# A change to a kernel

A Trainium2 kernel in Tile. Each change is traced through the code before it is run; then its result is given, and at the end why.

## The inputs

From the reference program:

~~~python
D_MODEL = 1024
BATCH = 1
SEQ = 1024
DEPTH = 1
GRID_W = 64
CTX_LEN = 256
SSD_EXPAND = 2
D_INNER = SSD_EXPAND * D_MODEL
SSD_HEADDIM = 64
SSD_HEADS = D_INNER // SSD_HEADDIM
SSD_GROUPS = 4
SSD_STATE = 128
SSD_CONV = 5
SSD_CHUNK = 128
D_BC = SSD_GROUPS * SSD_STATE
D_XBC = D_INNER + 2 * D_BC
POOL_WINDOWS = (2, 4, 8, 16)
POOL_WIDTH = D_MODEL
POOL_GROUPS = len(POOL_WINDOWS)
POOL_GROUP_DIM = POOL_WIDTH // POOL_GROUPS
IN_SPLITS = (D_INNER, D_INNER + D_XBC, D_INNER + D_XBC + 2 * SSD_HEADS,
             D_INNER + D_XBC + 2 * SSD_HEADS + POOL_WIDTH)
IN_COLS = IN_SPLITS[-1] + 2 * D_MODEL
MOE_GROUPS = 4
MOE_EXPERTS_PER_GROUP = 8
MOE_EXPERTS = MOE_GROUPS * MOE_EXPERTS_PER_GROUP
MOE_TOP_K = 2
D_EXPERT = 512
MOE_BLOCK = 256
DEEPNORM_ALPHA = (2.0 * DEPTH) ** 0.25
DEEPNORM_BETA = (8.0 * DEPTH) ** -0.25
NORM_EPS = 1e-5
kernel_name = 'hybrid_ssd_pool_hmoe_prefix_dit'
~~~

The reference program's inputs, by name, type and shape:

~~~text
x: float32 [1, 1024, 1024]
c: float32 [1, 1024]
ctx: float32 [1, 256, 1024]
c_ctx: float32 [1024]
w_ada: float32 [1, 1024, 6144]
b_ada: float32 [1, 6144]
w_in: float32 [1, 1024, 8256]
b_gate: float32 [1, 2048]
conv_w: float32 [1, 5, 3072]
conv_b: float32 [1, 3072]
dt_bias: float32 [1, 2, 32]
a_log: float32 [1, 2, 32]
d_skip: float32 [1, 32]
ssd_norm_g: float32 [1, 2048]
pool_w: float32 [1, 4, 256, 256]
pool_scale: float32 [1, 1024]
w_branch_a: float32 [1, 2048, 1024]
w_branch_b: float32 [1, 1024, 1024]
w_out: float32 [1, 1024, 1024]
ln1_g: float32 [1, 1024]
ln1_b: float32 [1, 1024]
ln2_g: float32 [1, 1024]
ln2_b: float32 [1, 1024]
w_router_group: float32 [1, 1024, 4]
b_router_group: float32 [1, 4]
w_router_expert: float32 [1, 4, 1024, 8]
b_router_expert: float32 [1, 4, 8]
w_expert_gate: float32 [1, 32, 1024, 512]
w_expert_up: float32 [1, 32, 1024, 512]
w_expert_down: float32 [1, 32, 512, 1024]
~~~

## The kernel

This version passes the check below. Parts that the changes do not touch are left out, as marked.

~~~python
import math
from contextlib import ExitStack
import numpy as np
import concourse.bacc as bacc
import concourse.bass as bass
import concourse.tile as tile
from concourse import mybir
from concourse.bass_utils import run_bass_kernel_spmd
F32 = mybir.dt.float32
F32R = mybir.dt.float32r
I32 = mybir.dt.int32
AF = mybir.ActivationFunctionType
OP = mybir.AluOpType
AX = mybir.AxisListType
PSUM = bass.MemoryType.PSUM
DRAM = bass.MemoryType.DRAM
P = 128
D = 1024
KD = D // P
L = 1024
LC = 256
NT = L // P
NCT = LC // P
GW = 64
GR = L // GW
DI = 2048
NH = 32
NU = DI // P
NG = 4
UPG = NU // NG
# ... lines 31 to 38 left out
NEG_BIG = -1.0e30
FIXED = (29, 30, 31)
FIX_CAP = 32
FIX_BASE = {e: i * FIX_CAP for i, e in enumerate(FIXED)}
NR = NE - len(FIXED)
N256, N192, N128, N64, N32 = 1, 4, 8, 12, 4
assert N256 + N192 + N128 + N64 + N32 == NR
# ... lines 46 to 50 left out
def _plan():
    row0 = ROW0
    r = 0
    kinds = {"D": [], "E": [], "S": [], "P": [], "Q": []}
    while r < NR:
        ne = max(1, P // CAPS[r])
        n = -(-CAPS[r] // P)
        k = "D" if CAPS[r] == 256 else "E" if CAPS[r] == 192 else {1: "S", 2: "P", 4: "Q"}[ne]
        kinds[k].append((r, row0, n, ne, k == "E"))
        row0 += n * P
        r += ne
    for c in SEQ:
        ORDER.append(kinds[c].pop(0))
    assert not any(kinds.values())
    return row0
NSTAT = _plan()
NOV = 24
NBLK = NSTAT // P + NOV
NXE = 4
RCT_N = 352
SLOT = 2048
NSA, NSB = 2, 14
NSP = 5
# ... lines 74 to 81 stand in the diff
BP_LOW = [(9, "l"), (9, "h"), (8, "l"), (8, "h"), (7, "l"), (7, "h"), (6, "l")]
BP_MID = [(i, m) for i in range(4) for m in "hl"]
BP_HIGH = [(6, "h"), (5, "l"), (5, "h"), (4, "l"), (4, "h")]
NBW = 2
LAG = 5
XE_AT = 14
NL = 3
N_GA = (14, 15)
ZDV = (1, 2)
SSD_DB = 2
WO_B, WO_A = (3, 7), (2, 5)
POOL_SEQ = (2, 3, 6, 7, 4, 5, 0, 1)
TAIL_P, TAIL_G = (2, 4, 5, 6), (0, 1, 2, 3, 4, 5, 6)
HP = 300
PS_BUFS = {"mm": 4, "tr": 1, "st": 1, "py": 2}
SM_C = 0
# ... lines 98 to 101 left out
SM_DS = SM_G + 16
SM_BG = SM_DS + 16
SM_PS = SM_BG + 16
# ... lines 105 to 107 left out
C_ID, C_PRE, C_SUF, C_SSUF, C_SPRE, C_ONE = range(6)
def emit(tc, ins, out, dbg=None, stop=99):
    nc = tc.nc
    es = ExitStack()
    with es:
        _emit(tc, nc, es, ins, out, dbg or (lambda *a: None), stop)
def bcast_rows(ap2d, n=P):
    return bass.AP(tensor=ap2d.tensor, offset=ap2d.offset, ap=[[0, n]] + [list(x) for x in ap2d.ap])
def _emit(tc, nc, es, ins, out, dbg, stop):
    V, S, G, T, Q = nc.vector, nc.scalar, nc.gpsimd, nc.tensor, nc.sync
    def pool(name, bufs=1, side=None):
        return tc.tile_pool(name=name, bufs=bufs, side=side, reuse_waits="tile")
    const = es.enter_context(tc.tile_pool(name="const", bufs=1))
    dram = es.enter_context(tc.tile_pool(name="dram", bufs=1, space=DRAM))
    psum = es.enter_context(tc.tile_pool(name="psum", bufs=1, space=PSUM))
    def bank(tag, dtype=F32):
        return psum.tile([P, 512], dtype, name=tag, bufs=PS_BUFS[tag])
    def quad(tag):
        return bank(tag).rearrange("p (a b) -> p a b", a=4)
    sm = const.tile([P, SM_N], F32, name="sm")
    Q.dma_start(sm, ins["sm"])
    cst = const.tile([P, 6, P], F32, name="cst")
    ident = cst[:, C_ID, :]
    ones = cst[:, C_ONE, :]
    eps_c = const.tile([P, 1], F32, name="eps_c")
    G.memset(eps_c, EPS)
    def smc(i, n=1):
        return sm[:, i:i + n]
    sr_d = dram.tile([64, L], F32, name="sr_d")
    yz_d = dram.tile([NU, P, L], F32, name="yz_d")
    yp_d = dram.tile([KD, P, L], F32, name="yp_d")
    mod_d = dram.tile([1, 4 * D], F32, name="mod_d")
    r0_d = dram.tile([L, D], F32, name="r0_d")
    h2_d = dram.tile([L, D], F32, name="h2_d")
    y2_d = dram.tile([2 * L, D], F32, name="y2_d")
    ga_d = dram.tile([2 * KD, P, L], F32, name="ga_d")
    def split(hi, lo, src, dve=False):
        if dve:
            V.tensor_copy(hi, src)
        else:
            S.activation(hi, src, AF.Copy)
        V.tensor_sub(lo, src, hi.bitcast(F32))
    def mm3(ps, lh, ll, rh, rl, start, stop, **kw):
        T.matmul(ps, lh, rh, start=start, stop=False, **kw)
        T.matmul(ps, lh, rl, start=False, stop=False, **kw)
        return T.matmul(ps, ll, rh, start=False, stop=stop, **kw)
# ... lines 154 to 159 stand in the diff
    hl = hpool.tile([P, KD, L], F32R, name="hl")
    ch = hpool.tile([P, KD, LC], F32R, name="ch")
    cl = hpool.tile([P, KD, LC], F32R, name="cl")
    tmx = hpool.tile([P, 2, NT, 64], F32, name="tmx")
    gst = hpool.tile([P, NT, 64], F32, name="gst")
    wtc = hpool.tile([P, NCT, 64], F32, name="wtc")
    cs = hpool.tile([P, KD, 32], F32, name="cs")
    wpool = mx.enter_context(pool("wpool"))
    def load_block(src):
        raw = wpool.tile([P, KD, P], F32, name="wraw", bufs=NWR)
        Q.dma_start(raw.rearrange("p k c -> p (k c)"), src)
        hi = wpool.tile([P, KD, P], F32R, name="whi", bufs=2)
        lo = wpool.tile([P, KD, P], F32R, name="wlo", bufs=2)
        with tc.high_priority(offset=HP):
            split(hi, lo, raw)
        return hi, lo
    w_blk = ins["w_blk"]
    def block_mm(hi, lo):
        res = []
        for q in range(2):
            ps = bank("mm")
            for k in range(KD):
                mm3(ps, hi[:, k, :], lo[:, k, :], hh[:, k, q * 512:(q + 1) * 512],
                    hl[:, k, q * 512:(q + 1) * 512], k == 0, k == KD - 1)
            res.append(ps)
        return res
    def block_mm_ctx(hi, lo):
        ps = bank("mm")
        for k in range(KD):
            mm3(ps[:, :LC], hi[:, k, :], lo[:, k, :], ch[:, k, :], cl[:, k, :], k == 0, k == KD - 1)
        return ps
    def ada_mm(ps, wa, k, n, start, stop):
        for q in range(n):
            T.matmul(ps[32 * q:32 * q + 32], cs[:, k, :], wa[:, q * 512:(q + 1) * 512], start=start, stop=stop)
    p1x = ExitStack()
    p1 = p1x.enter_context(pool("p1"))
    def t8(shape, name, dtype=F32):
        return p1.tile([P] + shape, dtype, name=name, tag="b8", bufs=NB8)
    def t5(shape, name, dtype=F32):
        return p1.tile([P] + shape, dtype, name=name, tag="b5", bufs=NB5)
    def t4(shape, name, dtype=F32):
        return p1.tile([P] + shape, dtype, name=name, tag="b4", bufs=NB4)
    def t2(shape, name, dtype=F32):
# ... lines 203 to 208 stand in the diff
        Q.dma_start(wa, ins["w_ada"][k * P:(k + 1) * P, 0:2 * D])
        if k == 0:
            Q.dma_start(cst, ins["cst"])
        ada_mm(pada, wa, k, 4, k == 0, k == KD - 1)
    hi, lo = load_block(ins["w_dt"])
    xts = []
    for t in range(NT + NCT):
        xt = (t5 if t in T5_XT else t4)([D], "xt")
        src = ins["x"][t * P:(t + 1) * P] if t < NT else ins["ctx"][(t - NT) * P:(t - NT + 1) * P]
        Q.dma_start(xt, src)
        xts.append(xt)
    mrow = t2([512], "mrow")
    V.tensor_copy(mrow, pada)
    mod = p1.tile([P, 4, 4, 2], F32, name="mod")
    pt = quad("tr")
    for i in range(4):
        T.transpose(pt[:, i], mrow[:, i * P:(i + 1) * P], ident)
    V.tensor_tensor(mod, pt.rearrange("p i (q r) -> p q i r", r=32)[:, :, :, 0:2],
                    smc(SM_BADA, 16).rearrange("p (q i) -> p q i", q=4).unsqueeze(3).to_broadcast([P, 4, 4, 2]),
# ... lines 228 to 230 left out
    dbg("mod", mod)
    V.tensor_scalar(smc(SM_CW, 24 * (KCONV + 1)), smc(SM_CW, 24 * (KCONV + 1)), 0.5, None, op0=OP.mult)
    V.tensor_scalar(smc(SM_BG, 24), smc(SM_BG, 24), 0.5, None, op0=OP.mult)
    LT = L + LC
    NTT = NT + NCT
    nh = [0]
    def to_h(grp, k):
        j, dh, dl, o = (0, hh, hl, grp[0] * P) if grp[0] < NT else (1, ch, cl, 0)
        w = len(grp) * P
        pt = quad("mm")
        for i, t in enumerate(grp):
            T.transpose(pt[:, i, :], xts[t][:, k * P:(k + 1) * P], ident)
        hf = t2([512], "hf")
        pv = pt.rearrange("p a b -> p (a b)")[:, :w]
        if nh[0] % 3 == 2:
            S.activation(hf[:, :w], pv, AF.Identity, scale=mod[:, 8 + k, j:j + 1], bias=mod[:, k, j:j + 1])
        else:
            V.tensor_scalar(hf[:, :w], pv, mod[:, 8 + k, j:j + 1], mod[:, k, j:j + 1], op0=OP.mult, op1=OP.add)
        S.activation(dh[:, k, o:o + w], hf[:, :w], AF.Copy)
        (V if nh[0] % 3 == 1 else G).tensor_tensor(dl[:, k, o:o + w], hf[:, :w], dh[:, k, o:o + w].bitcast(F32),
                                                   op=OP.subtract)
        nh[0] += 1
    pd = [bank("py"), bank("py"), bank("st")]
# ... lines 254 to 256 left out
    for q in range(2):
        for k in range(KD):
            mm3(pd[q], hi[:, k, :], lo[:, k, :], hh[:, k, q * 512:(q + 1) * 512], hl[:, k, q * 512:(q + 1) * 512],
                k == 0, k == KD - 1)
            to_h(grps[q + 1], k)
    for k in range(KD):
        mm3(pd[2][:, :LC], hi[:, k, :], lo[:, k, :], ch[:, k, :], cl[:, k, :], k == 0, k == KD - 1)
    dbg("hh", hh.bitcast(F32)); dbg("hl", hl.bitcast(F32))
    dbg("ch", ch.bitcast(F32)); dbg("cl", cl.bitcast(F32))
    xr = t5([LT], "xr")
    for q, ps in enumerate(pd):
        w = 512 if q < 2 else LC
        S.activation(xr[:, q * 512:q * 512 + w], ps[:, :w], AF.Identity, bias=smc(SM_DTB))
    def dt_chain():
        neg_a = p1.tile([P, 1], F32, name="neg_a")
        S.activation(neg_a, smc(SM_AL), AF.Exp)
# ... lines 273 to 275 left out
        S.activation(u, u, AF.Exp, scale=-1.0)
        w1 = t5([LT], "w1")
        V.tensor_scalar(w1, u, 1.0, None, op0=OP.add)
# ... lines 279 to 282 left out
        V.tensor_tensor(u, u, w1, op=OP.mult)
        V.tensor_tensor(ln, ln, u, op=OP.subtract)
        V.scalar_tensor_tensor(ln, xr, 0.0, ln, op0=OP.max, op1=OP.add)
# ... lines 286 to 308 left out
        def sums(which, ctx=False):
            ps = bank("st").rearrange("p (c h) -> p c h", h=64)
            for dr in range(2):
                sl = slice(dr * 32, dr * 32 + 32)
# ... lines 313 to 324 left out
        ps = sums((C_SSUF, C_SPRE), ctx=True)
        V.tensor_tensor(wtc, tm[:, NT:, 64:], ps[:, 0:NCT], op=OP.add)
        S.activation(wtc, wtc, AF.Exp)
        ps = sums((C_PRE, C_SUF))
        V.tensor_tensor(tmx[:, 0], tm[:, 0:NT, 64:], ps, op=OP.subtract)
        ps = sums((C_SSUF, C_SPRE))
        V.tensor_tensor(tmx[:, 1], tm[:, 0:NT, 64:], ps, op=OP.add)
        S.activation(tmx[:, 1], tmx[:, 1], AF.Exp)
        ps = sums((C_ONE, C_ONE))
        S.activation(gst[:, :, 0:32], ps[:, :, 0:32], AF.Exp)
        for c in range(NT):
            S.activation(gst[:, c, 32:], ps[:, NT - 1 - c, 32:], AF.Exp)
    dts = {}
    invs = {}
    def pool_block(b, ps):
# ... lines 340 to 343 left out
        if b % 2 == 0:
            invs[g] = t4([L], "inv")
            Q.dma_start(invs[g], bcast_rows(ins["inv"][g]))
        inv = invs[g]
        G.memset(ub[:, 0:hw], 0.0)
        G.memset(ub[:, hw + GR:hw + GR + hw], 0.0)
        for q in range(2):
            S.activation(ub[:, hw + 8 * q:hw + 8 * q + 8].rearrange("p r w -> p (r w)"), ps[q], AF.Copy)
        a = ub
        n = GR + kw
        st = 1
        while 2 * st < kw:
            n -= st
            bb = t8([GR + 16, GW], "us")
            G.tensor_tensor(bb[:, 0:n], a[:, 0:n], a[:, st:st + n], op=OP.add)
            a = bb
            st *= 2
        uc = t5([GR, GW + 16], "uc")
        G.memset(uc[:, :, 0:hw], 0.0)
        G.memset(uc[:, :, hw + GW:hw + GW + hw], 0.0)
        (G if kw <= 4 else V).tensor_tensor(uc[:, :, hw:hw + GW], a[:, 0:GR], a[:, st:st + GR], op=OP.add)
        a = uc
        n = GW + kw
        st = 1
        while st < kw:
            n -= st
            bb = t5([GR, GW + 16], "ud")
            V.tensor_tensor(bb[:, :, 0:n], a[:, :, 0:n], a[:, :, st:st + n], op=OP.add)
            a = bb
            st *= 2
        df = t4([L], "df")
# ... lines 375 to 377 left out
        dh = t4([L], "dh", F32R)
        dl = t4([L], "dl", F32R)
        split(dh, dl, df)
        dts[b] = (dh, dl)
    def pool_mix(g):
        raw = t2([2, 256], "pwr")
        Q.dma_start(raw, ins["pool_w"][g].rearrange("(k p) d -> p k d", p=P))
        phi = t2([2, 256], "phi", F32R)
        plo = t2([2, 256], "plo", F32R)
        split(phi, plo, raw)
        for m in range(2):
            for q in range(2):
                pq = bank("py")
                sl = slice(q * 512, q * 512 + 512)
                for k in range(2):
                    xh, xl = dts[2 * g + k]
                    mm3(pq, phi[:, k, m * P:(m + 1) * P], plo[:, k, m * P:(m + 1) * P], xh[:, sl],
                        xl[:, sl], k == 0, k == 1)
# ... lines 396 to 401 stand in the diff
            pool_mix(POOL_SEQ[n - 1] // 2)
# ... lines 403 to 408 stand in the diff
        mx.close()
# ... lines 410 to 416 stand in the diff
        x0 = CO if ctx else 0
        n = x0 + L
        raw = sp.tile([P, CO + L + 4], F32, name="craw", bufs=1)
        G.memset(raw[:, 0:2], 0.0)
# ... lines 421 to 594 stand in the diff
    if stop <= 3:
        return
    kept = es.enter_context(pool("kept"))
    wk = kept.tile([P, 2, NT], F32, name="wk")
    xidx = kept.tile([P, NBLK], I32, name="xidx")
    yidx = kept.tile([P, NBLK], I32, name="yidx")
    xfix = kept.tile([P, 1], I32, name="xfix")
    tab = kept.tile([1, 64 + 1], I32, name="tab")
    m5 = kept.tile([P, D], F32, name="m5")
    def row(pool_, src, name, tag=None):
        t = pool_.tile([P, D], F32, name=name, tag=tag or name, bufs=1)
        Q.dma_start(t, bcast_rows(src))
        return t
    mg = ExitStack()
    mpool = mg.enter_context(pool("mpool"))
    NQ = 2
    TQ = L // NQ
# ... lines 612 to 614 left out
    m2 = mpool.tile([P, D], F32, name="m2")
    def load_wo(n, k0, k1, new):
        sl = slice(n * 512, (n + 1) * 512)
        for k in range(k0, k1, 2):
            raw = new().rearrange("p k c -> p (k c)").rearrange("p (k c) -> p k c", k=2)
            Q.dma_start(raw, ins["w_out"][k * P:(k + 2) * P, sl].rearrange("(k p) c -> p k c", p=P))
            G.tensor_tensor(raw, raw, m2[:, sl].unsqueeze(1).to_broadcast([P, 2, 512]), op=OP.mult)
            split(woh[n][:, k:k + 2], wol[n][:, k:k + 2], raw)
    with pool("b_sb", side="right") as bp:
        zt = {}
        for i, m in BP_LOW:
            zt[i, m] = bp.tile([P, 2, TQ], F32R, name="z%s%d" % (m, i))
        zraws = [bp.tile([P, 2, TQ], F32, name="zraw%d" % i) for i in range(2)]
        braws = [bp.tile([P, KD, P], F32, name="braw%d" % i) for i in range(NBRAW)]
        for i, m in BP_MID + BP_HIGH:
            zt[i, m] = bp.tile([P, 2, TQ], F32R, name="z%s%d" % (m, i))
        def ring(tiles):
            tiles.append(tiles.pop(0))
            return tiles[-1]
        def wpair(src):
            raw = ring(braws)
            Q.dma_start(raw.rearrange("p k c -> p (k c)"), src)
            hi = bp.tile([P, KD, P], F32R, name="bhi", bufs=NBW)
            lo = bp.tile([P, KD, P], F32R, name="blo", bufs=NBW)
# ... lines 639 to 644 stand in the diff
            zs = {}
            def load_z(src, u0, key):
                raw = ring(zraws)
                ld = Q.dma_start(raw, src[u0:u0 + 2, :, sl].rearrange("u p t -> p u t"))
                i = nz[0] % NZ
                nz[0] += 1
                zh, zl = zt[i, "h"], zt[i, "l"]
                split(zh, zl, raw, nz[0] in ZDV)
                zs[key + u0 // 2] = (zh, zl)
                return ld
            def products(ps, src, n0, nk):
                hi, lo = wpair(src)
                for k in range(KD):
                    zh, zl = zs[(n0 + k) // 2]
                    last = mm3(ps, hi[:, k, :], lo[:, k, :], zh[:, k % 2], zl[:, k % 2],
                               n0 % NU + k == 0, n0 % NU + k == nk - 1)
                return last
            def gates(db):
                gt = bp.tile([P, TQ], F32, name="gt", bufs=2)
                Q.dma_start(gt, ga_d[db, :, sl])
                return gt
            for u0 in range(0, KD, 2):
                load_z(yp_d, u0, NU // 2)
            for db in range(KD):
                pb = bank("mm")
                last = products(pb, ins["wb_blk"][db], NU, KD)
                gt = gates(KD + db)
# ... lines 672 to 682 stand in the diff
                        T.matmul(ps, ones, ssq[:, sl], start=True, stop=True)
                    V.tensor_scalar(ssq[:, sl], ps, 4.0 / DI, 16.0 * EPS, op0=OP.mult, op1=OP.add)
                    S.activation(ssq[:, sl], ssq[:, sl], AF.Sqrt)
                    V.reciprocal(ssq[:, sl], ssq[:, sl])
                if q == NQ - 1 and db in WO_B:
                    load_wo(0, 2 * WO_B.index(db), 2 * WO_B.index(db) + 2, lambda: ring(braws))
# ... lines 689 to 695 stand in the diff
                V.tensor_tensor(ms[q][:, db], ms[q][:, db], gt, op=OP.add)
                if q == NQ - 1 and db in WO_A:
                    k = 2 * (len(WO_B) + WO_A.index(db))
                    load_wo(0, k, k + 2, lambda: ring(braws))
    kp.close()
    def stats(pool_, r):
        st = pool_.tile([P, 2, V.BN_STATS_DIM], F32, name="bst", bufs=2)
        for n in range(2):
            V.bn_stats(st[:, n], r[n])
        ag = pool_.tile([P, V.BN_AGGR_DIM], F32, name="bag", bufs=2)
        V.bn_aggr(ag, st)
        rs = pool_.tile([P, 1], F32, name="brs", bufs=2)
        S.activation(rs, ag[:, 1:2], AF.Sqrt, bias=eps_c)
        V.reciprocal(rs, rs)
        return ag, rs
    ewa = es.enter_context(pool("ewa", side="right"))
    rg = ExitStack()
    gp = rg.enter_context(pool("gp", side="right"))
    r0g = row(gp, ins["ln"][0], "r0g")
    r0b = row(gp, ins["ln"][1], "r0b")
    lgt = gp.tile([P, NT, 36], F32, name="lgt")
    G2 = row(gp, mod_d[0, 2 * D:3 * D], "G2")
    B2 = row(gp, mod_d[0, D:2 * D], "B2")
    mhl = [[gp.tile([P, KD, P], F32R, name=n) for n in ("mh0", "ml0")]]
    ct = gp.tile([P, RCT_N], F32, name="rct")
    Q.dma_start(ct, ins["rct"])
    wr = gp.tile([P, KD, 36], F32, name="wr")
    Q.dma_start(wr, ins["w_r"].rearrange("(k p) e -> p k e", p=P))
    br = gp.tile([P, 36], F32, name="br")
    Q.dma_start(br, bcast_rows(ins["b_r"][0]))
# ... lines 726 to 731 left out
    G.memset(bsum[:, 0], 0.0)
    pos = bank("tr")[:, 0:NT * NE].rearrange("p (t e) -> p t e", e=NE)
    NF = len(FIXED)
    assert FIXED == tuple(range(NE - NF, NE)) and NF * FIX_CAP <= P
    pidf = bank("mm")[:, 0:4]
    ohhf = gp.tile([P, NT, 2, 4], F32R, name="ohhf")
    G.memset(ohhf.bitcast(F32), 0.0)
    def b2(a, n):
        return a.unsqueeze(2).to_broadcast([a.shape[0], a.shape[1], n])
    def b1_(a, n):
        return a.unsqueeze(1).to_broadcast([a.shape[0], n, a.shape[1]])
    def choose(t):
        def tl(shape, name):
            return gp.tile([P] + shape, F32, name=name, bufs=2)
        def first(src, vmax, iota, name):
            w = tl([src.shape[1]], name)
            V.scalar_tensor_tensor(w, src, vmax, iota, op0=OP.is_lt, op1=OP.add)
# ... lines 749 to 755 left out
        V.tensor_reduce(gmax, lg, axis=AX.X, op=OP.max)
        gi = first(lg, gmax, io4, "g")
        msk = tl([4], "msk")
        V.tensor_scalar(msk, io4, gi, NEG_BIG, op0=OP.not_equal, op1=OP.mult)
        lem = tl([NE], "lem")
        V.tensor_tensor(lem.rearrange("p (g e) -> p g e", g=4), le.rearrange("p (g e) -> p g e", g=4),
                        msk.unsqueeze(2).to_broadcast([P, 4, 8]), op=OP.add)
        V.tensor_reduce(v1, lem, axis=AX.X, op=OP.max)
        i1 = first(lem, v1, io32, "e1")
        V.tensor_scalar(o1, io32, i1, None, op0=OP.is_equal)
        V.scalar_tensor_tensor(lem, o1, 3.0 * NEG_BIG, lem, op0=OP.mult, op1=OP.add)
        V.tensor_reduce(v2, lem, axis=AX.X, op=OP.max)
        i2 = first(lem, v2, io32, "e2")
        A = gp.tile([P, NE], F32, name="A", bufs=LAG + 1)
        V.tensor_scalar(o2, io32, i2, None, op0=OP.is_equal)
        V.tensor_tensor(A, o1, o2, op=OP.add)
# ... lines 772 to 774 left out
    def place(t, A):
# ... lines 776 to 781 left out
        V.tensor_scalar(okf, pf, float(FIX_CAP), None, op0=OP.is_lt)
        pb = tl([NF], "pb")
        V.tensor_tensor(pb, pf, ct[:, 341:341 + NF], op=OP.add)
        of = tl([2, NF], "of")
# ... lines 786 to 790 left out
        V.tensor_reduce(lv, lp, axis=AX.X, op=OP.add)
        lo = lv[:, 0]
        V.tensor_copy(ohhf[:, t, :, 0], lv[:, 1])
        ohlf = gp.tile([P, 2, P], F32R, name="ohlf", bufs=1)
        last = V.tensor_tensor(ohlf, b1_(iop, 2), b2(lo, P), op=OP.is_equal)
# ... lines 796 to 798 left out
    def weights():
        S.activation(ge, ge, AF.Exp)
        pg = kept.tile([P, NT], F32, name="pg")
        V.tensor_reduce(pg, ge, axis=AX.X, op=OP.add)
# ... lines 803 to 809 left out
    with pool("o_sb") as op_:
# ... lines 811 to 813 left out
        b1 = op_.tile([P, D], F32, name="b1", tag="hx", bufs=2)
        V.tensor_scalar(G2, G2, 1.0, None, op0=OP.add)
        V.tensor_tensor(b1, r0b, G2, op=OP.mult)
        V.tensor_tensor(B2, B2, b1, op=OP.add)
        V.tensor_tensor(G2, G2, r0g, op=OP.mult)
# ... lines 819 to 821 left out
        for kk in range(2):
# ... lines 823 to 830 left out
        for kk in range(2):
# ... lines 832 to 840 left out
        V.tensor_scalar(r0g, r0g, ALPHA, None, op0=OP.mult)
        V.tensor_scalar(r0b, r0b, ALPHA, None, op0=OP.mult)
        def begin(t):
# ... lines 844 to 846 left out
            if t == 1:
                mhl.append([op_.tile([P, KD, P], F32R, name=n) for n in ("mh1", "ml1")])
            if t == 2 and NL == 3:
                mhl.append([op_.tile([P, KD, P], F32R, name=n, tag="wor", bufs=2) for n in ("mh2", "ml2")])
# ... lines 851 to 854 left out
        def wout(r, mh, ml, n, hi_first=False):
            sl = slice(n * 512, (n + 1) * 512)
# ... lines 857 to 935 left out
    PER = SLOT // 512
    NSTEP = 2 * KD + 2 * KE
    def load_w(evs):
        ne = len(evs)
        kc = PER // ne
        res = []
        for i0 in range(0, NSTEP, kc):
            w = wslot([ne, kc, 512])
            f = slice(i0 % PER * 512, (i0 % PER + kc) * 512)
            for i, ev in enumerate(evs):
                if isinstance(ev, int):
                    src = ins["w_e"][ev, i0 // PER, :, f]
                else:
                    src = ins["w_e"][bass.ds(ev, 1), i0 // PER, :, f].rearrange("a p f -> p (a f)")
                dst = w[:, i].rearrange("p k f -> p (k f)")
# ... lines 951 to 972 left out
    with pool("gq", side="right") as gq:
# ... lines 974 to 986 left out
        for w, src in late:
# ... lines 988 to 991 left out
        pc = bank("st")
# ... lines 993 to 1000 left out
        V.tensor_scalar(kr, kr, kc, None, op0=OP.is_gt)
        rk = tl([1], "rk", NE)
        V.tensor_reduce(rk, kr, axis=AX.X, op=OP.add)
        V.scalar_tensor_tensor(rk, fixed, 64.0, rk, op0=OP.mult, op1=OP.add)
# ... lines 1005 to 1014 left out
        V.tensor_tensor(rem, cc, cap, op=OP.subtract)
# ... lines 1016 to 1018 left out
        V.tensor_reduce(nb, nbx, axis=AX.X, op=OP.add)
# ... lines 1020 to 1029 left out
        T.matmul(rows, ones[e32], dg, start=True, stop=True)
# ... lines 1031 to 1036 left out
        V.tensor_tensor(sl_, sl_, pos, op=OP.add)
        V.tensor_tensor(o12, o12, sl_.unsqueeze(1).to_broadcast([P, 2, NT, NE]), op=OP.mult)
# ... lines 1039 to 1061 left out
        V.tensor_tensor(ovs, ovs, nb, op=OP.add)
        V.scalar_tensor_tensor(oh[:, 1], ct[e32, 0:NE], ovs, oh[:, 1], op0=OP.is_lt, op1=OP.mult)
        pt = bank("py")[0:1, 0:65]
# ... lines 1065 to 1073 left out
    for n, shape, bufs in (("ey", [D], 2), ("eh", [DE], 1), ("ehh", [4, P], 2), ("ehl", [4, P], 2), ("xh", [KD, P], 2),
                           ("xl", [KD, P], 2)):
        ep.tile([P] + shape, F32, name=n, bufs=bufs)
    def split_w(w, i):
        hi = ep.tile([P, 512], F32R, name="sh", bufs=NSP)
        lo = ep.tile([P, 512], F32R, name="sl", bufs=NSP)
        S.activation(hi, w, AF.Copy)
        V.tensor_tensor(lo, w, hi.bitcast(F32), op=OP.subtract)
        return hi, lo
    scat = []
    def block(idx, w, ne, W=P):
        exact = ne > 1
        R = ne * W
        H = P // 2
        xs = []
# ... lines 1089 to 1106 left out
        def product(pss, s0, ls, nk):
            tiles, kc = w
            for k in range(nk):
# ... lines 1110 to 1114 left out
                else:
                    hi, lo = split_w(wt[:, 0], k)
# ... lines 1117 to 1132 left out
        hs = []
        for pg, pu, y, (_, _, half) in zip(*pgu, ys, idx):
            h = ep.tile([P, DE], F32, name="eh", bufs=1)
            n = H if half else R
            if half:
                pg, pu = folded(y[0:H, 0:512], pg), folded(y[0:H, 512:], pu)
# ... lines 1139 to 1152 left out
        for n in range(2):
            pss = [bank("py") for _ in idx]
            product(pss, 2 * KD + n * KE, hs, KE)
            sl = slice(n * 512, (n + 1) * 512)
# ... lines 1157 to 1188 left out
    pys = {}
# ... lines 1190 to 1210 left out
    pys = {}
    for i, t in enumerate(TAIL_P):
        pys[t] = [bank(b) for b in (("mm", "mm"), ("mm", "mm"), ("py", "py"), ("tr", "st"))[i]]
# ... lines 1214 to 1216 left out
    for t in range(NT):
        x1 = r0t[t]
        y = ys[t]
        if t in TAIL_P:
            i = TAIL_P.index(t)
            src = pys[t]
# ... lines 1223 to 1226 left out
        else:
            for k in range(2):
                V.scalar_tensor_tensor(x1, y[:, k], wk[:, k, t:t + 1], x1, op0=OP.mult, op1=OP.add)
            src = [x1[:, 0:512], x1[:, 512:]]
# ... lines 1231 to 1239 left out
def layouts(x, c, ctx, c_ctx, w_ada, b_ada, w_in, b_gate, conv_w, conv_b, dt_bias, a_log, d_skip,
# ... lines 1241 to 1262 left out
    cst = np.stack([j == i, j <= i, j >= i, j > i, j < i, j >= 0 * i], axis=1).astype(f)
# ... lines 1264 to 1277 left out
    key = np.where(isfix, NEG_BIG, 31 - e)
# ... lines 1279 to 1295 left out
    def blocks(m, kt):
# ... lines 1297 to 1332 left out
~~~

## The check

Each version is built for the chip and then run in the instruction-level simulator with its race detector on. The run must end, and the outputs must be finite and agree with the reference within bounds. A version can fail by a data race, a semaphore race, a deadlock, NaN or inf, wrong values, a read of memory that it has not written, or a refusal by the build. The simulator fills memory that was never written with NaN and refuses most reads of bytes that still belong to an earlier tile. Tile gives a tile its slot at its first write; tiles of one tag take their slots in the order in which the code first writes them, while other ready work may be reordered; a deadlock over slots is found when the kernel is built.

## Change 1, to the kernel above

~~~diff
--- before.py
+++ after.py
@@ -74,8 +74,11 @@
 NB8, NB5, NB4, NB2 = 4, 5, 6, 5
 T5_XT = (2, 3, 4, 5)
 NWR = 1
-NCTB, NBTOK, NST, NRB, NK2 = 1, 1, 2, 2, 9
-GSH = 2
+NRB, NES, NK2 = 2, 4, 6
+AT_OLD = {"ctx": 2, "x0": 4, "x1": 6, "cst": 9, "s0": 14, "s1": 20, "s2": 26, "s3": 30}
+AT_NEW = {"bt": 8, "b0": 10, "b1": 12, "ctx": 14, "x0": 16, "x1": 18, "cst": 21, "s0": 25, "s1": 29, "s2": 33, "s3": 37,
+          "c0": 40, "c1": 43}
+G_POOL, G_TAIL = 6, 2
 NZ = 10
 NRR = 4
 NBRAW = 3
@@ -154,6 +157,7 @@
     kp = ExitStack()
     keep = kp.enter_context(pool("keep", side="right"))
     ssq = keep.tile([P, L], F32, name="ssq")
+    csk = keep.tile([P, KD], F32, name="csk")
     mx = ExitStack()
     hpool = mx.enter_context(pool("hpool"))
     hh = hpool.tile([P, KD, L], F32R, name="hh")
@@ -203,6 +207,7 @@
         return p1.tile([P] + shape, dtype, name=name, tag="b2", bufs=NB2)
     G.memset(cs, 0.0)
     S.activation(cs[:, :, 0:2], smc(SM_C, 16).rearrange("p (k c) -> p k c", c=2), AF.Silu)
+    V.tensor_copy(csk, cs[:, :, 0])
     pada = bank("py")
     for k in range(KD):
         wa = t8([2 * D], "wa")
@@ -396,6 +401,13 @@
                 yf = t2([512], "yf")
                 S.activation(yf, pq, AF.Copy, scale=smc(SM_PS + 2 * g + m))
                 Q.dma_start(yp_d[2 * g + m, :, sl], yf)
+    def gate(b, new):
+        hi, lo = load_block(w_blk[48 + b])
+        pg = block_mm(hi, lo)
+        for q in range(2):
+            gg = new([512], "gg")
+            S.activation(gg, pg[q], AF.Tanh, bias=smc(SM_BG + b), scale=0.5)
+            (Q if b < NU - G_TAIL else G).dma_start(ga_d[b, :, q * 512:(q + 1) * 512], gg)
     for n, b in enumerate(POOL_SEQ):
         ps = block_mm(*load_block(w_blk[40 + b]))
         if n and n % 2 == 0:
@@ -403,6 +415,8 @@
         pool_block(b, ps)
         if n == 0:
             dt_chain()
+        if n < G_POOL:
+            gate(n, t2)
     pool_mix(POOL_SEQ[-1] // 2)
     p1x.close()
     if stop <= 2:
@@ -410,7 +424,10 @@
         return
     spx = ExitStack()
     sp = spx.enter_context(pool("sp"))
+    order = ExitStack()
+    order.enter_context(tc.manual_schedule(engines={T.engine, Q.engine}))
     CO = LC + 4
+    gv = gst.rearrange("p c (d h) -> p c d h", d=2)
     def k2(shape, name, dtype=F32):
         return sp.tile([P] + shape, dtype, name=name, tag="k2", bufs=NK2)
     def conv(ps_list, b, name, ctx):
@@ -421,174 +438,241 @@
         G.memset(raw[:, n + 2:n + 4], 0.0)
         if ctx:
             G.memset(raw[:, LC + 2:LC + 6], 0.0)
-            S.activation(raw[:, 2:2 + LC], ps_list[2][:, :LC], AF.Copy)
         for q in range(2):
             S.activation(raw[:, x0 + 2 + q * 512:x0 + 514 + q * 512], ps_list[q], AF.Copy)
-        o = sp.tile([P, CO + L if ctx else L], F32, name=name, tag={"bT": "xs"}.get(name, name),
-                    bufs={"xT": 2, "bT": 1, "cT": NCTB}[name])
+        if ctx:
+            S.activation(raw[:, 2:2 + LC], ps_list[2][:, :LC], AF.Copy)
+        o = sp.tile([P, CO + L if ctx else L], F32, name=name, bufs=2 if name == "xT" else 1)
         S.activation(o, raw[:, 0:n], AF.Identity, scale=smc(SM_CW + b * KCONV), bias=smc(SM_CB + b))
         for j in range(1, KCONV):
             V.scalar_tensor_tensor(o, raw[:, j:j + n], smc(SM_CW + b * KCONV + j), o, op0=OP.mult, op1=OP.add)
         S.activation(raw[:, 0:n], o, AF.Tanh)
         V.scalar_tensor_tensor(o, raw[:, 0:n], 1.0, o, op0=OP.add, op1=OP.mult)
         return o
-    macc = [None]
-    def mod_rows(i):
-        s, k = i // KD, i % KD
-        if k == 0:
-            macc[0] = sp.tile([P, 512], F32, name="macc")
-            G.memset(macc[0], 0.0)
-            for q in range(4):
-                Q.dma_start(macc[0][32 * q:32 * q + 1], ins["b_ada_r"][:, (4 * s + q) * 512:(4 * s + q + 1) * 512])
-        ps = bank("tr")
-        for h in range(2):
-            wr = sp.tile([P, 1024], F32, name="wr", bufs=1)
-            c0 = 2 * D + s * 2048 + h * 1024
-            Q.dma_start(wr, ins["w_ada"][k * P:(k + 1) * P, c0:c0 + 1024])
-            ada_mm(ps[64 * h:64 * h + 64], wr, k, 2, True, True)
-        V.tensor_tensor(macc[0], macc[0], ps, op=OP.add)
-        if k == KD - 1:
-            for q in range(4):
-                Q.dma_start(mod_d[:, (4 * s + q) * 512:(4 * s + q + 1) * 512], macc[0][32 * q:32 * q + 1])
-    GLAST = G
-    def gate(b):
-        hi, lo = load_block(w_blk[48 + b])
-        pg = block_mm(hi, lo)
-        for q in range(2):
+    n_in = NU - G_TAIL - G_POOL
+    gates_of = [[G_POOL + un // 2] if un % 2 == 0 and un // 2 < n_in else [] for un in range(NU)]
+    gates_of[NU - 1] = list(range(NU - G_TAIL, NU))
+    blocks = [16, 32, 36]
+    for un in range(NU):
+        blocks += [16 + un + 1] if un + 1 < NU else []
+        blocks += [un] + [48 + b for b in gates_of[un]]
+        blocks += [32 + un // UPG + 1, 36 + un // UPG + 1] if un % UPG == UPG - 1 and un + 1 < NU else []
+    loaded = [load_block(w_blk[blocks[0]])]
+    at = [0]
+    steps = {}
+    def trio():
+        for f in steps.pop(at[0], ()):
+            f()
+        at[0] += 1
+    def products(b, ctx=False):
+        assert blocks.pop(0) == b
+        hi, lo = loaded.pop()
+        if blocks:
+            loaded.append(load_block(w_blk[blocks[0]]))
+        res = []
+        for q in range(3 if ctx else 2):
+            ps = bank("mm")
+            for k in range(KD):
+                trio()
+                if q < 2:
+                    sl = slice(q * 512, (q + 1) * 512)
+                    mm3(ps, hi[:, k, :], lo[:, k, :], hh[:, k, sl], hl[:, k, sl], k == 0, k == KD - 1)
+                else:
+                    mm3(ps[:, :LC], hi[:, k, :], lo[:, k, :], ch[:, k, :], cl[:, k, :], k == 0, k == KD - 1)
+            res.append(ps)
+        return res
+    def gate_in(b):
+        for q, ps in enumerate(products(48 + b)):
             gg = k2([512], "gg")
-            S.activation(gg, pg[q], AF.Tanh, bias=smc(SM_BG + b), scale=0.5)
-            (Q if b < NU - GSH else GLAST).dma_start(ga_d[b, :, q * 512:(q + 1) * 512], gg)
-    def group(g):
-        hi, lo = load_block(w_blk[32 + g])
-        bT = conv(block_mm(hi, lo) + [block_mm_ctx(hi, lo)], 16 + g, "bT", True)
-        hi, lo = load_block(w_blk[36 + g])
-        cT = conv(block_mm(hi, lo), 20 + g, "cT", False)
-        bt = sp.tile([P, NCT, P], F32, name="bt", bufs=1)
-        pt = quad("tr")
-        for c in range(NCT):
-            T.transpose(pt[:, c, :], bT[:, c * P:(c + 1) * P], ident)
-        V.tensor_copy(bt, pt[:, 0:NCT])
-        btok = sp.tile([P, NT, P], F32, name="btok", bufs=NBTOK)
-        cb = sp.tile([P, NT, P], F32, name="cb", bufs=1)
-        for q in range(2):
-            pt = quad("tr")
-            for i in range(4):
-                sl = slice(CO + (4 * q + i) * P, CO + (4 * q + i + 1) * P)
-                T.transpose(pt[:, i, :], bT[:, sl], ident)
-            V.tensor_copy(btok[:, 4 * q:4 * q + 4], pt)
-            pc = quad("tr")
-            for i in range(4):
-                sl = slice((4 * q + i) * P, (4 * q + i + 1) * P)
-                sb = slice(CO + (4 * q + i) * P, CO + (4 * q + i + 1) * P)
-                T.matmul(pc[:, i, :], bT[:, sb], cT[:, sl], start=True, stop=True)
-            V.tensor_copy(cb[:, 4 * q:4 * q + 4], pc)
-        return bt, btok, cb, cT
+            S.activation(gg, ps, AF.Tanh, bias=smc(SM_BG + b), scale=0.5)
+            stores.append((ga_d[b, :, q * 512:(q + 1) * 512], gg))
+    stores = []
+    def flush():
+        for dst, src in stores:
+            Q.dma_start(dst, src)
+        stores.clear()
     def x_block(u):
-        hi, lo = load_block(w_blk[16 + u])
-        return conv(block_mm(hi, lo) + [block_mm_ctx(hi, lo)], u, "xT", True)
-    gv = gst.rearrange("p c (d h) -> p c d h", d=2)
-    xTs = [x_block(0)]
+        return conv(products(16 + u, True), u, "xT", True)
+    def group_blocks(g):
+        return conv(products(32 + g, True), 16 + g, "bT", True), conv(products(36 + g), 20 + g, "cT", False)
+    xT_next = x_block(0)
+    bT, cT = group_blocks(0)
     for un in range(NU):
         g = un // UPG
-        if un % UPG == 0:
-            bt, btok, cb, cT = group(g)
-        xT = xTs.pop(0)
-        if un == 0:
-            dbg("xT0", xT[:, CO:])
-        st = sp.tile([P, NT, 2, P], F32, name="st", bufs=NST)
-        pt = quad("tr")
-        for c in range(NCT):
-            T.transpose(pt[:, c, :], xT[:, c * P:(c + 1) * P], ident)
-        cxs = k2([NCT, 2, P], "cxs")
-        for dr in range(2):
-            V.tensor_tensor(cxs[:, :, dr, :].rearrange("p c (h e) -> p c h e", h=2),
-                            pt[:, 0:NCT].rearrange("p c (h e) -> p c h e", h=2),
-                            wtc[:, :, dr * 32 + 2 * un:dr * 32 + 2 * un + 2].unsqueeze(3).to_broadcast(
-                                [P, NCT, 2, 64]), op=OP.mult)
-        pst = bank("st")[:, 0:256]
-        for c in range(NCT):
-            T.matmul(pst, bt[:, c, :], cxs[:, c].rearrange("p d e -> p (d e)"), start=(c == 0), stop=(c == NCT - 1))
-        S.activation(st[:, 0].rearrange("p d e -> p (d e)"), pst, AF.Copy)
-        xtok = sp.tile([P, NT, P], F32, name="xtok", bufs=2)
-        for q in range(2):
+        first = un % UPG == 0
+        xT = xT_next
+        when = AT_NEW if first else AT_OLD
+        at[0] = 0
+        todo = {}
+        def step(key, f):
+            todo.setdefault(when.get(key, key), []).append(f)
+        if first:
+            bt = sp.tile([P, NCT, P], F32, name="bt", bufs=1)
+            btok = sp.tile([P, NT, P], F32, name="btok", bufs=1)
+            cb = sp.tile([P, NT, P], F32, name="cb", bufs=1)
+            def bt_ctx():
+                pt = quad("tr")
+                for c in range(NCT):
+                    T.transpose(pt[:, c, :], bT[:, c * P:(c + 1) * P], ident)
+                V.tensor_copy(bt, pt[:, 0:NCT])
+            def b_tok(q):
+                pt = quad("py")
+                for i in range(4):
+                    T.transpose(pt[:, i, :], bT[:, CO + (4 * q + i) * P:CO + (4 * q + i + 1) * P], ident)
+                V.tensor_copy(btok[:, 4 * q:4 * q + 4], pt)
+            def c_b(q):
+                pc = quad("py")
+                for i in range(4):
+                    sl = slice((4 * q + i) * P, (4 * q + i + 1) * P)
+                    sb = slice(CO + (4 * q + i) * P, CO + (4 * q + i + 1) * P)
+                    T.matmul(pc[:, i, :], bT[:, sb], cT[:, sl], start=True, stop=True)
+                V.tensor_copy(cb[:, 4 * q:4 * q + 4], pc)
+            step("bt", bt_ctx)
+            for q in range(2):
+                step("b%d" % q, lambda q=q: b_tok(q))
+                step("c%d" % q, lambda q=q: c_b(q))
+        st = sp.tile([P, NT, 2, P], F32, name="st", bufs=1)
+        xtok = sp.tile([P, NT, P], F32, name="xtok", bufs=1)
+        own = {}
+        def x_ctx():
+            pt = quad("st")
+            for c in range(NCT):
+                T.transpose(pt[:, c, :], xT[:, c * P:(c + 1) * P], ident)
+            cxs = own["cxs"] = k2([NCT, 2, P], "cxs")
+            for dr in range(2):
+                V.tensor_tensor(cxs[:, :, dr, :].rearrange("p c (h e) -> p c h e", h=2),
+                                pt[:, 0:NCT].rearrange("p c (h e) -> p c h e", h=2),
+                                wtc[:, :, dr * 32 + 2 * un:dr * 32 + 2 * un + 2].unsqueeze(3).to_broadcast(
+                                    [P, NCT, 2, 64]), op=OP.mult)
+        def x_tok(q):
             pt = quad("tr")
             for i in range(4):
                 T.transpose(pt[:, i, :], xT[:, CO + (4 * q + i) * P:CO + (4 * q + i + 1) * P], ident)
             S.activation(xtok[:, 4 * q:4 * q + 4], pt, AF.Copy)
-        xs = sp.tile([P, 2, NT, P], F32, name="xs", bufs=1)
-        for dr in range(2):
-            V.tensor_tensor(xs[:, dr].rearrange("p c (h e) -> p c h e", h=2),
-                            xtok.rearrange("p c (h e) -> p c h e", h=2),
-                            tmx[:, 1, :, dr * 32 + 2 * un:dr * 32 + 2 * un + 2].unsqueeze(3).to_broadcast(
-                                [P, NT, 2, 64]), op=OP.mult)
-        for s in range(NT - 1):
-            pst = bank("st")[:, 0:256].rearrange("p (d e) -> p d e", d=2)
+            if q:
+                xs = own["xs"] = sp.tile([P, 2, NT, P], F32, name="xs", bufs=1)
+                for dr in range(2):
+                    V.tensor_tensor(xs[:, dr].rearrange("p c (h e) -> p c h e", h=2),
+                                    xtok.rearrange("p c (h e) -> p c h e", h=2),
+                                    tmx[:, 1, :, dr * 32 + 2 * un:dr * 32 + 2 * un + 2].unsqueeze(3).to_broadcast(
+                                        [P, NT, 2, 64]), op=OP.mult)
+        def c_state():
+            pst = bank("st")[:, 0:256]
+            for c in range(NCT):
+                T.matmul(pst, bt[:, c, :], own["cxs"][:, c].rearrange("p d e -> p (d e)"), start=(c == 0),
+                         stop=(c == NCT - 1))
+            S.activation(st[:, 0].rearrange("p d e -> p (d e)"), pst, AF.Copy)
+        def scan(n):
+            pst = bank("tr" if n % 2 == 0 else "st").rearrange("p (s d e) -> p s d e", s=2, d=2)
+            xs = own["xs"]
+            ss = [s for s in (2 * n, 2 * n + 1) if s < NT - 1]
+            for s in ss:
+                for dr in range(2):
+                    c = s if dr == 0 else NT - 1 - s
+                    T.matmul(pst[:, s % 2, dr, :], btok[:, c, :], xs[:, dr, c, :], start=True, stop=True)
+            for s in ss:
+                sv = st[:, s].rearrange("p d (h e) -> p d h e", h=2)
+                nv = st[:, s + 1].rearrange("p d (h e) -> p d h e", h=2)
+                with tc.high_priority(offset=HP):
+                    G.tensor_tensor(nv, sv, gv[:, s, :, 2 * un:2 * un + 2].unsqueeze(3).to_broadcast([P, 2, 2, 64]),
+                                    op=OP.mult)
+                    V.tensor_tensor(st[:, s + 1], st[:, s + 1], pst[:, s % 2], op=OP.add)
+        step("ctx", x_ctx)
+        for q in range(2):
+            step("x%d" % q, lambda q=q: x_tok(q))
+        step("cst", c_state)
+        for n in range(4):
+            step("s%d" % n, lambda n=n: scan(n))
+        ess = [None] * 4
+        def factors(n):
+            rb = sp.tile([P, 2, 2, 256], F32, name="rb", bufs=NRB)
             for dr in range(2):
-                c = s if dr == 0 else NT - 1 - s
-                T.matmul(pst[:, dr, :], btok[:, c, :], xs[:, dr, c, :], start=True, stop=True)
-            sv = st[:, s].rearrange("p d (h e) -> p d h e", h=2)
-            nv = st[:, s + 1].rearrange("p d (h e) -> p d h e", h=2)
-            G.tensor_tensor(nv, sv, gv[:, s, :, 2 * un:2 * un + 2].unsqueeze(3).to_broadcast([P, 2, 2, 64]),
-                            op=OP.mult)
-            V.tensor_tensor(st[:, s + 1], st[:, s + 1], pst, op=OP.add)
-        if un >= GSH:
-            gate(un - GSH)
-        mod_rows(un)
-        hi, lo = load_block(w_blk[un])
-        pz = block_mm(hi, lo)
+                src = sr_d[dr * 32 + 2 * un:dr * 32 + 2 * un + 2, n * 256:n * 256 + 256]
+                Q.dma_start(rb[:, dr], bcast_rows(src))
+            for dr, sg in ((0, 1), (1, -1)):
+                rv = rb[:, dr].rearrange("p h (i c) -> p h i c", i=2)
+                G.affine_select(rv, rv, pattern=[[0, 2], [0, 2], [sg, P]], base=0, channel_multiplier=-sg,
+                                compare_op=OP.is_ge, fill=NEG_BIG)
+            for ih in range(2):
+                for dr in range(2):
+                    for h in range(2):
+                        hd = dr * 32 + 2 * un + h
+                        e = rb[:, dr, h, ih * P:(ih + 1) * P]
+                        S.activation(e, e, AF.Exp, bias=tmx[:, 0, 2 * n + ih, hd:hd + 1])
+            ess[n] = sp.tile([P, 2, 2, P], F32, name="es", bufs=NES)
+            V.tensor_tensor(ess[n], rb[:, 0].rearrange("p h (i c) -> p h i c", i=2),
+                            rb[:, 1].rearrange("p h (i c) -> p h i c", i=2), op=OP.add)
+        def weigh(n):
+            V.tensor_tensor(ess[n], ess[n], cb[:, 2 * n:2 * n + 2].unsqueeze(1).to_broadcast([P, 2, 2, P]), op=OP.mult)
+        for n in range(4):
+            step(1 + 8 * n, lambda n=n: factors(n))
+            step(44 + n if first else 3 + 8 * n, lambda n=n: weigh(n))
+        Fs = [None] * 2
+        def decays(q):
+            F = Fs[q] = sp.tile([P, 2, 512], F32, name="F", bufs=2)
+            for h in range(2):
+                r = sr_d[2 * un + h:2 * un + h + 1, q * 512:q * 512 + 512]
+                Q.dma_start(F[64 * h:64 * h + 64], bass.AP(tensor=r.tensor, offset=r.offset,
+                                                           ap=[[0, 64], [32 * L, 2], [1, 512]]))
+            S.activation(F, F, AF.Exp)
+        for q in range(2):
+            step(22 + 6 * q, lambda q=q: decays(q))
+        step(15, flush)
+        for key in sorted(todo):
+            steps[key] = todo[key]
         if un + 1 < NU:
-            xTs.append(x_block(un + 1))
+            xT_next = x_block(un + 1)
+        szs = []
+        for ps in products(un):
+            sz = k2([512], "sz")
+            S.activation(sz, ps, AF.Tanh, scale=0.5)
+            V.scalar_tensor_tensor(sz, sz, 1.0, ps, op0=OP.add, op1=OP.mult)
+            szs.append(sz)
+        for b in gates_of[un]:
+            gate_in(b)
+        while steps:
+            trio()
+        pys = []
+        for q in range(2):
+            F = Fs[q]
+            raw = [quad("mm"), quad("mm")]
+            for i in reversed(range(4)):
+                c = 4 * q + i
+                for dr in range(2):
+                    T.matmul(raw[dr][:, i, :], st[:, c if dr == 0 else NT - 1 - c, dr, :],
+                             cT[:, c * P:(c + 1) * P], start=True, stop=True)
+            with tc.high_priority(offset=HP):
+                for dr in range(2):
+                    V.tensor_tensor(F[:, dr], raw[dr].rearrange("p a b -> p (a b)"), F[:, dr], op=OP.mult)
+            G.tensor_tensor(F[:, 0], F[:, 0], F[:, 1], op=OP.add)
         for q in range(2):
             py = quad("py")
-            for hf in range(2):
-                rb = sp.tile([P, 2, 2, 256], F32, name="rb", bufs=NRB)
-                for dr in range(2):
-                    src = sr_d[dr * 32 + 2 * un:dr * 32 + 2 * un + 2, q * 512 + hf * 256:q * 512 + hf * 256 + 256]
-                    Q.dma_start(rb[:, dr], bcast_rows(src))
-                for ih in range(2):
-                    i = 2 * hf + ih
-                    c = 4 * q + i
-                    sl = slice(c * P, c * P + P)
-                    rv = rb[:, :, :, ih * P:(ih + 1) * P]
-                    e = k2([2, 2, P], "e")
-                    G.affine_select(e[:, 0], rv[:, 0], pattern=[[0, 2], [1, P]], base=0, channel_multiplier=-1,
-                                    compare_op=OP.is_ge, fill=NEG_BIG)
-                    G.affine_select(e[:, 1], rv[:, 1], pattern=[[0, 2], [-1, P]], base=0, channel_multiplier=1,
-                                    compare_op=OP.is_ge, fill=NEG_BIG)
-                    for dr in range(2):
-                        for h in range(2):
-                            hd = dr * 32 + 2 * un + h
-                            S.activation(e[:, dr, h], e[:, dr, h], AF.Exp, bias=tmx[:, 0, c, hd:hd + 1])
-                    V.tensor_tensor(e[:, 0], e[:, 0], e[:, 1], op=OP.add)
-                    V.tensor_tensor(e[:, 0], e[:, 0], cb[:, c:c + 1, :].to_broadcast([P, 2, P]), op=OP.mult)
-                    ce = k2([2, 2, P], "ce")
-                    S.activation(ce, rv, AF.Exp)
-                    cev = ce.rearrange("p d h e -> p (d h) e")
-                    V.tensor_tensor(cev, cev, cT[:, sl].unsqueeze(1).to_broadcast([P, 4, P]), op=OP.mult)
-                    for h in range(2):
-                        hs = slice(64 * h, 64 * h + 64)
-                        T.matmul(py[hs, i, :], xtok[:, c, hs], e[:, 0, h, :], start=True, stop=False)
-                        T.matmul(py[hs, i, :], st[:, c, 0, hs], ce[:, 0, h, :], start=False, stop=False)
-                        T.matmul(py[hs, i, :], st[:, NT - 1 - c, 1, hs], ce[:, 1, h, :], start=False, stop=True)
-            sl = slice(q * 512, q * 512 + 512)
-            y = k2([512], "y")
+            for i in reversed(range(4)):
+                c = 4 * q + i
+                for h in range(2):
+                    hs = slice(64 * h, 64 * h + 64)
+                    T.matmul(py[hs, i, :], xtok[:, c, hs], ess[c // 2][:, h, c % 2, :], start=True, stop=True)
+            pys.append(py)
+        for q in range(2):
+            sq = slice(q * 512, q * 512 + 512)
+            y, sz = Fs[q][:, 1], szs[q]
             V.scalar_tensor_tensor(y, xT[:, CO + q * 512:CO + q * 512 + 512], smc(SM_DS + un),
-                                   py.rearrange("p a b -> p (a b)"), op0=OP.mult, op1=OP.add)
+                                   pys[q].rearrange("p a b -> p (a b)"), op0=OP.mult, op1=OP.add)
+            V.tensor_tensor(y, y, Fs[q][:, 0], op=OP.add)
             if un in (0, 5):
                 dbg("y%d_%d" % (un, q), y)
-            sz = k2([512], "sz")
-            S.activation(sz, pz[q], AF.Tanh, scale=0.5)
-            V.scalar_tensor_tensor(sz, sz, 1.0, pz[q], op0=OP.add, op1=OP.mult)
             V.tensor_tensor(y, y, sz, op=OP.mult)
             S.activation(sz, y, AF.Square)
             if un == 0:
-                G.tensor_copy(ssq[:, sl], sz)
+                G.tensor_copy(ssq[:, sq], sz)
             else:
-                G.tensor_tensor(ssq[:, sl], ssq[:, sl], sz, op=OP.add)
+                V.tensor_tensor(ssq[:, sq], ssq[:, sq], sz, op=OP.add)
             S.activation(y, y, AF.Copy, scale=smc(SM_G + un))
-            Q.dma_start(yz_d[un, :, sl], y)
-    for b in range(NU - GSH, NU):
-        gate(b)
+            stores.append((yz_d[un, :, sq], y))
+        if un % UPG == UPG - 1 and un + 1 < NU:
+            bT, cT = group_blocks(g + 1)
+    flush()
+    order.close()
     dbg("ssq", ssq)
     spx.close()
     mx.close()
@@ -639,6 +723,26 @@
             with tc.high_priority(offset=HP):
                 split(hi, lo, raw)
             return hi, lo
+        accs = {}
+        def mod_rows(n):
+            acc = accs[n] = bp.tile([P, 512], F32, name="macc", bufs=1)
+            G.memset(acc, 0.0)
+            Q.dma_start(acc[0:1], ins["b_ada_r"][:, n * 512:(n + 1) * 512])
+            for k in range(KD):
+                w = bp.tile([P, 512], F32, name="wmr", bufs=2)
+                Q.dma_start(w, ins["w_ada"][k * P:(k + 1) * P, 2 * D + n * 512:2 * D + (n + 1) * 512])
+                V.scalar_tensor_tensor(acc, w, csk[:, k:k + 1], acc, op0=OP.mult, op1=OP.add)
+        def mod_sum(n, last):
+            acc = accs.pop(n)
+            ps = bank("st")
+            with tc.issue_after(last.ins):
+                T.matmul(ps, ones, acc, start=True, stop=True)
+            c, h = n // 2, slice(n % 2 * 512, n % 2 * 512 + 512)
+            if c in (0, 3):
+                S.activation((m2 if c == 0 else m5)[:, h], ps, AF.Copy)
+            else:
+                S.activation(acc[0:1], ps[0:1], AF.Copy)
+                Q.dma_start(mod_d[:, n * 512:(n + 1) * 512], acc[0:1])
         nz = [0]
         for q in range(NQ):
             sl = slice(q * TQ, (q + 1) * TQ)
@@ -672,11 +776,11 @@
                 V.scalar_tensor_tensor(ms[q][:, db], gt, 1.0, pb, op0=OP.add, op1=OP.mult)
                 if db in (0, KD - 1):
                     for u0 in range(0, 2 * NZ - KD, 2) if db == 0 else range(2 * NZ - KD, NU, 2):
-                        ld = load_z(yz_d, u0, 0)
-                        if q == 0 and u0 == 0:
-                            with tc.issue_after(ld.ins):
-                                for t, c in ((m2, 0), (m5, 3)):
-                                    Q.dma_start(t, bcast_rows(mod_d[0, c * D:(c + 1) * D]))
+                        load_z(yz_d, u0, 0)
+                if q == 0:
+                    if db:
+                        mod_sum(db - 1, last)
+                    mod_rows(db)
                 if db == SSD_DB:
                     ps = bank("tr")
                     with tc.issue_after(last.ins):
@@ -689,7 +793,9 @@
             for db in range(KD):
                 pa = bank("mm")
                 for kk in range(2):
-                    products(pa, ins["wa_blk"][db, :, kk * D:(kk + 1) * D], kk * KD, NU)
+                    last = products(pa, ins["wa_blk"][db, :, kk * D:(kk + 1) * D], kk * KD, NU)
+                if q == 0 and db == 0:
+                    mod_sum(KD - 1, last)
                 gt = gates(db)
                 V.scalar_tensor_tensor(gt, gt, 1.0, pa, op0=OP.add, op1=OP.mult)
                 G.tensor_tensor(gt, gt, ssq[:, sl], op=OP.mult)
~~~

### Trace

1. The diff, hunk by hunk.
 - Constants: `NES=4`, `NK2=6`, step tables `AT_OLD`/`AT_NEW`, and `G_POOL, G_TAIL = 6, 2`.
 - `csk` [P,8] joins `keep`, copied from `cs[:, :, 0]`.
 - `gate(b, new)` runs in p1 on tag `b2` and PSUM `mm`.
 - `manual_schedule` fixes the T and Q order for the SSD phase.
 - `conv` moves its ctx copy and changes bufs.
 - The SSD body is rewritten around `trio()` steps, with tiles `rb`, `es`, `F`, `st`, `xtok` and a deferred `stores` list.
 - `mod_rows`/`mod_sum` move into `b_sb` with `macc` and `wmr`, PSUM `st`, and outputs `m2`, `m5`, `mod_d`.

2. Gate coverage. p1 gives b=0..5. `n_in = 16-2-6 = 8`, so even un 0..14 give 6..13, and un=15 gives 14 and 15. All 16 `ga_d` entries are written once. The `G` branch in `gate` is never taken.

3. Block list against calls. The list is 16,32,36, then for un=0: 17,0,54; un=1: 18,1; un=3: 20,3,33,37; un=15: 15,62,63. The calls are `x_block(0)`, `group_blocks(0)`, `x_block(un+1)`, `products(un)`, gates, and `group_blocks(g+1)` at un=3,7,11. They match the asserts. The prefetch holds two `whi`/`wlo` pairs, current and next. The slot it takes belonged to the block before, whose matmuls are already emitted.

4. With T and Q fixed, can a tile's first write precede, in emitted order, the last use of the tile whose slot it takes?
 - `mm` (4): x_block takes 3 and `conv` reads them. `products(un)` takes the fourth and the first again, after that read. The gate takes two, then the raw quads take two per q, each pair read before the next pair.
 - `tr` (1): `bt_ctx`, `x_tok` and even scans each emit their read before the next opens.
 - `st` (1): `x_ctx` (V read), `c_state` (S read), odd scans; also sequential.
 - `py` (2): `b_tok` and `c_b` are read at once, and the two final banks fit.

 No PSUM tag waits forward.

5. Deferred stores. A `gg` or `F[:,1]` stays live until `step(15, flush)` of the next unit. `decays` opens new `F` tiles at 22 and 28, after 15. Tag `k2` has six slots: un=0 uses cxs, sz, sz, gg, gg; un=1 adds cxs as the sixth and flushes at 15 before its sz tiles take old slots. At un=15 the sequence is cxs, sz, sz, gg×4. By the second gg the un=14 gg slots are already flushed, in trio 15 of `products(15)`. By the fourth gg un=15's cxs slot can be free too, as it was last read by `c_state` at 9. The final `flush()` covers the rest.

6. Do all steps run, and in a usable order? For un%4==0 there are 24+16+16=56 trios, and the last step is 47. `c_b` at 40 and 43 precedes `weigh` at 44..47, so `cb` is written first. Odd units have 40 trios with last step 30. Un=15 has 48, and `while steps` would drain any remainder. In `AT_OLD`, ctx 2, cst 9, x1 6 and s0 14 give `cxs`, `xs` and `st` before use. In `AT_NEW`, bt 8 and cst 21 keep `bt` first. The closures read `xT`, `bT` and `cT` before these names are rebound to new tiles.

7. Single-buffer tiles. `st`, `xtok` and `es` are last read by T at unit end and rewritten at steps ≥1 of the next. `cT` is last read by the raw matmuls, before `group_blocks`. `xT` has two slots, and the un+1 tile replaces un-1, whose y is emitted. These close through tile dependencies.

8. Arithmetic of the new decay. Before, `ce = exp(sr)*cT` fed the state matmul. Now `raw[dr]` = stᵀ·cT and is multiplied by `F`. The factor depends only on head and time, and `F[64h:64h+64]` loads row `dr*32+2un+h` through stride `32*L`, so it factors out exactly. `st[:, c if dr == 0 else NT-1-c, dr, :]` keeps the old indices.

9. `factors`: pattern `[sg,P]`, multiplier `-sg`, keeps c≥p for dr 0 and c≤p for dr 1, as before. The bias index `2n+ih` equals the chunk. `ess[c//2][:, h, c%2]` matches the h,i layout, and `cb[:, 2n:2n+2]` broadcasts over h. The intra-chunk product is `start=True, stop=True` in disjoint slices. Clearing written-bits over the bank is harmless because nothing accumulates there, as the Trainium skill's PSUM page describes.

10. Could V read a scan bank while T writes its other half? Both s matmul pairs are emitted before either V add, and Tile serializes same-bank accesses of two engines within one tensor. That closes the bank question. For s=6 only half 0 is written, and only half 0 is read.

11. The y tail. `y` overwrites `F[:,1]` after the G add reads it, which is a tracked hazard on one tile. `F[:,0]` is then added, `sz` gates, and `ssq` accumulates after the un=0 copy. Each V op has at most one PSUM input.

12. `mod_rows(n)`: the bias lies on partition 0 only, and the other partitions are zeroed. Eight products with `csk[:, k]` follow, then `ones` sums over partitions and gives every row the full sum. Columns `2D+n*512` match the removed `2D+s*2048+h*1024+...`. c=0 and c=3 fill `m2` and `m5`; c=1 and c=2 go to `mod_d`, which `B2` and `G2` read. `m2` is complete during q=0, while `load_wo` runs at q=1. `macc` has one slot, and `mod_sum(db-1)` is emitted before `mod_rows(db)`. `csk` lives until `kp.close()`, after `mod_sum(7)`.

13. Does the SSD phase fit? Bytes in sp: 5152 + 10272 + 5136 + 4096 + 1024 + 4096 + 4096 + 8192 + 4096 + 8192 + 12288 + 8192 + 8192 + 8192 = 91216. hpool is 89600, wpool 20480, keep 4128, const about 4.1 KB. The sum is about 209.5 thousand, against about 208 KiB usable (by the SBUF page of the Trainium skill). It fits by roughly 3 KB, with only `sm`'s exact width unseen.

14. Does `b_sb` fit? bp is 80+8+12+16+4+6 = 126 KiB. The sizes of `ms`, `woh` and `wol` are in left-out lines, so the total cannot be formed. Growth is 6 KiB, and this stays the main open build risk.

15. p1: `gg` in tag `b2` is written by S and freed by its Q store, with no reader held across later tiles. The lines of `dt_chain` are partly unseen.

16. Weighing. No fault was established. The riskiest new access is the deferred `F[:,1]` store beside the next `decays` load; `step(15, flush)` before `step(22 + 6 * q, ...)` closes it. The remaining doubt is space in `b_sb` and the fixed T/Q order. The forecast is that the version should pass.

Verdict before the run: it passes the check (chance of passing: 79 in 100).

### Result

The version passed the check. It also gave the right result on a Trainium2 chip.

## Why change 1 passed

A near version deadlocked:

~~~text
DeadlockException: Deadlock detected!
Tile xs_2194 (needed by I-2195, InstTensorTensor from kernel.py::556) is waiting for a slot of tag 'xs' (without tag= or offset=, a tile's tag is its name) of pool 'sp' (bufs=1); all of that tag's slots are held by bT_1958.
Tile wraw_2489 (needed by I-2490, InstDMACopy from kernel.py::174) is waiting for a slot of tag 'wraw' (without tag= or offset=, a tile's tag is its name) of pool 'wpool' (bufs=1); all of that tag's slots are held by wraw_2355.
[cut]
~~~

From that version to this one:

~~~diff
--- before.py
+++ after.py
@@ -75,5 +75,5 @@
 T5_XT = (2, 3, 4, 5)
 NWR = 1
-NRB, NES, NK2 = 2, 6, 6
+NRB, NES, NK2 = 2, 4, 6
 AT_OLD = {"ctx": 2, "x0": 4, "x1": 6, "cst": 9, "s0": 14, "s1": 20, "s2": 26, "s3": 30}
 AT_NEW = {"bt": 8, "b0": 10, "b1": 12, "ctx": 14, "x0": 16, "x1": 18, "cst": 21, "s0": 25, "s1": 29, "s2": 33, "s3": 37,
@@ -443,6 +443,5 @@
         if ctx:
             S.activation(raw[:, 2:2 + LC], ps_list[2][:, :LC], AF.Copy)
-        o = sp.tile([P, CO + L if ctx else L], F32, name=name, tag={"bT": "xs"}.get(name, name),
-                    bufs=2 if name == "xT" else 1)
+        o = sp.tile([P, CO + L if ctx else L], F32, name=name, bufs=2 if name == "xT" else 1)
         S.activation(o, raw[:, 0:n], AF.Identity, scale=smc(SM_CW + b * KCONV), bias=smc(SM_CB + b))
         for j in range(1, KCONV):
~~~

The tightest place is `bT`, whose life grew. `AT_NEW` puts `c_b`, its last reader, at steps 40 and 43, but `x_tok(1)` first writes `xs` at 18 and `scan(0)` reads `xs` on T at 25. With T's order fixed by `manual_schedule`, `c_b` cannot run ahead of that scan. The passing line gives `bT` its own tag: `o = sp.tile(..., name=name, bufs=2 if name == "xT" else 1)`.

The near version kept `tag={"bT": "xs"}` with one slot. The message says `xs_2194` waits for a slot held by `bT_1958`: `xs` needs `c_b` finished, `c_b` stands behind the scan on T, and the scan needs `xs`. The `wraw_2489` wait on `wraw_2355` is likely a consequence: the stalled T keeps weight slots, so a split cannot free `wraw`. The message does not name T's instructions.

The kernel before the change shared the tag safely, because `group(g)` emitted every read of `bT` before that unit's `xs`. The slot wait comes from the message, the cycle from the code. With its own slot, `bT` is next written by `group_blocks(g + 1)` at un=3, 7, 11, after step 43 of that group's first unit.

The trace in hindsight. The outcome was right, but step 7 did not check the deciding tile: its single-buffer list has `cT`, not `bT`, and step 4 tested only PSUM tags for forward waits.

False: step 1, "changes bufs". The bufs stay 2, 1, 1 for `xT`, `bT`, `cT`; what changes is that `bT` loses tag `xs`. Step 7 also lists `es` among the single-buffer tiles, but `NES` is 4: it has four slots, one for each of a unit's four tiles.

The sums recount: 91216, 89600 and 20480 bytes, 126 KiB, and trio counts 56, 40 and 48. Step 13's const figure rested on left-out lines, step 14 could form no total without them, and step 15 rested on partly unseen ones. The result settles space in both phases and the fixed T/Q order. Step 5's `flush` reasoning holds, but the near run did not test it.

To carry over. When a change delays a tile's last reader under a fixed engine order, list every tile sharing its tag, and check that none that has to take its slot is first written, and then needed on that engine, before that reader.
